# A change to a kernel

A Trainium2 kernel in Tile. Each change is traced through the code before it is run; then its result is given, and at the end why.

## The inputs

From the reference program:

~~~python
D_MODEL = 1024
BATCH = 1
SEQ = 1024
DEPTH = 1
CHUNK = 64
P_DIM = 256
SB_HEAD_DIM = 64
SB_WIDTH = 3 * D_MODEL // 8
SB_HEADS = SB_WIDTH // SB_HEAD_DIM
SB_QBLOCK = 128
ML_HEADS = 4
ML_WIDTH = 3 * D_MODEL // 8
ML_HEAD_DIM = ML_WIDTH // ML_HEADS
CONV_K = 4
SGU_WIDTH = D_MODEL - SB_WIDTH - ML_WIDTH
SGU_GROUPS = 4
SGU_GROUP_DIM = SGU_WIDTH // SGU_GROUPS
SGU_BLOCK = 128
IN_SPLITS = (SB_WIDTH, SB_WIDTH, SB_WIDTH, ML_WIDTH, ML_WIDTH, ML_WIDTH, ML_WIDTH, ML_HEADS, ML_HEADS, SGU_WIDTH, SGU_WIDTH)
N_IN = 3 * SB_WIDTH + 4 * ML_WIDTH + 2 * ML_HEADS + 2 * SGU_WIDTH
N_GROUPS = 4
EXPERTS_PER_GROUP = 8
N_EXPERTS = N_GROUPS * EXPERTS_PER_GROUP
TOP_K = 2
D_EXPERT = D_MODEL // 4
MOE_BLOCK = 512
EPS = 1e-6
kernel_name = "hymba_style_sb_mlstm_gmlp_hmoe_ple"
F32 = jnp.float32
~~~

The reference program's inputs, by name, type and shape:

~~~text
x: float32 [1, 1024, 1024]
p: float32 [1, 1, 1024, 256]
norm1_g: float32 [1, 1024]
w_in: float32 [1, 1024, 3208]
conv_w: float32 [1, 4, 768]
conv_b: float32 [1, 768]
igate_b: float32 [1, 4]
fgate_b: float32 [1, 4]
mnorm_g: float32 [1, 384]
sb_out_g: float32 [1, 384]
sgu_ln_g: float32 [1, 256]
sgu_ln_b: float32 [1, 256]
sgu_w: float32 [1, 4, 128, 128]
sgu_b: float32 [1, 4, 128]
sgu_out_g: float32 [1, 256]
w_out: float32 [1, 1024, 1024]
norm2_g: float32 [1, 1024]
router_gw: float32 [1, 1024, 4]
router_gb: float32 [1, 4]
router_ew: float32 [1, 1024, 32]
router_eb: float32 [1, 32]
w_gate: float32 [1, 32, 1024, 256]
w_up: float32 [1, 32, 1024, 256]
w_down: float32 [1, 32, 256, 1024]
ple_norm_g: float32 [1, 1024]
ple_gate_w: float32 [1, 1024, 1024]
ple_proj_w: float32 [1, 256, 1024]
final_g: float32 [1024]
~~~

## The kernel

This version passes the check below. Parts that the changes do not touch are left out, as marked.

~~~python
import math
from contextlib import ExitStack
import concourse.bass as bass
import concourse.tile as tile
from concourse import mybir
from concourse.bass import ds
from concourse.masks import make_identity
from concourse._compat import with_exitstack
F32 = mybir.dt.float32
F16 = mybir.dt.float16
I32 = mybir.dt.int32
AF = mybir.ActivationFunctionType
OP = mybir.AluOpType
AX = mybir.AxisListType
PSUM = bass.MemoryType.PSUM
DRAM = bass.MemoryType.DRAM
P = 128
S = 1024
D = 1024
NT = S // P
KT = D // P
EPS = 1e-6
SW = 64.0
ISW = 1.0 / SW
HA = 6
DA = 64
WA = HA * DA
HM = 4
DM = 96
WM = HM * DM
WU = 256
NG = 4
CQA, CKA, CVA = 0, 384, 768
CQB, CKB, CVB, COB = 1152, 1536, 1920, 2304
CUC = 2696
NE = 32
EPG = 8
DE = 256
CAP = 128
BIG = 1 << 20
# ... lines 41 to 46 stand in the diff
                  router_gw, router_gb, router_ew, router_eb, w_gate, w_up, w_down,
                  ple_norm_g, ple_gate_w, ple_proj_w, final_g, out, dbg=None, stop=99):
    nc = tc.nc
    dbg = dbg or {}
    def pool(c, name, bufs=1, side="left", space=None):
        kw = {"space": space} if space is not None else {"side": side, "reuse_waits": "tile"}
        return c.enter_context(tc.tile_pool(name=name, bufs=bufs, **kw))
    const = pool(ctx, "const")
    dram = pool(ctx, "dram", space=DRAM)
    ps = pool(ctx, "ps", 1, space=PSUM)
    small = pool(ctx, "small", 4)
    jk = const.tile([P, D], F16, name="jk")
    turn = {}
    def bank(which, name, dt=F32, n=512):
        i = turn.get(which, 0)
        turn[which] = i + 1
        b = which[i % len(which)]
        return ps.tile([P, n], dt, tag="b" + b, name=name)
    def tap(name, view, src):
        if name in dbg:
            nc.sync.dma_start(view(dbg[name]), src)
    def rows(src, n):
        return bass.AP(tensor=src.tensor, offset=src.offset, ap=[[0, P], [1, n]])
    def rsq(ms, n, cnt, name, tag):
        a = small.tile([P, n], F32, name=name + "a", tag=tag + "a")
        nc.vector.tensor_scalar(a, ms, 1.0 / cnt, EPS, op0=OP.mult, op1=OP.add)
# ... lines 73 to 75 left out
    def rnorm(src, n, name, tag):
        ms = small.tile([P, 1], F32, name=name, tag=tag + "m")
        nc.scalar.activation(jk[:, :n], src, AF.Square, accum_out=ms)
        return rsq(ms, 1, n, name, tag)
    def split(hi, lo, src, scale):
        nc.scalar.activation(hi, src, AF.Copy, scale=scale)
        nc.vector.scalar_tensor_tensor(lo, src, scale, hi, op0=OP.mult, op1=OP.subtract)
    def mm3(o, a, w, first, last):
        nc.tensor.matmul(o, a[0], w[0], start=first, stop=False)
        nc.tensor.matmul(o, a[0], w[1], start=False, stop=False)
        nc.tensor.matmul(o, a[1], w[0], start=False, stop=last)
# ... lines 87 to 89 left out
    ident = const.tile([P, P], F32, name="ident")
    make_identity(nc, ident)
    identh = const.tile([P, P], F16, name="identh")
    nc.vector.tensor_copy(identh, ident)
    negm = const.tile([P, P], F16, name="negm")
    nc.vector.memset(negm, 0.0)
    nc.gpsimd.affine_select(negm, negm, pattern=[[-1, P]], compare_op=OP.is_gt, fill=-60000.0,
# ... lines 97 to 101 left out
    tri = const.tile([P, P], F16, name="tri")
# ... lines 103 to 105 left out
    ones = const.tile([P, P], F16, name="ones")
    nc.vector.memset(ones, 1.0)
    one1 = const.tile([P, 1], F32, name="one1")
    nc.vector.memset(one1, 1.0)
    gy = const.tile([P, D], F32, name="gy")
    COLS = const.tile([P, NT, P], F32, name="COLS")
    gates = const.tile([P, NT, 8], F32, name="gates")
    vec = const.tile([P, 64], F32, name="vec")
    zqk = dram.tile([2 * WM, S], F32, name="zqk")
    zvb = dram.tile([S, HM * (DM + 1)], F32, name="zvb")
    zob = dram.tile([S, WM], F32, name="zob")
    zyc = dram.tile([S, WU], F32, name="zyc")
    mxd = dram.tile([HM, S], F32, name="mxd")
    dcd = dram.tile([HM, NT], F32, name="dcd")
    hn2s = dram.tile([S, 2 * D], F16, name="hn2s")
    h2s = dram.tile([S, D], F32, name="h2s")
    pps = dram.tile([S, D], F32, name="pps")
    tab = dram.tile([S * NE, 4], I32, name="tab")
    ys = dram.tile([2 * S, D], F32, name="ys")
    cL = ExitStack()
    hp = pool(cL, "hT")
    hTh = hp.tile([P, KT, S], F16, name="hTh")
# ... lines 128 to 137 stand in the diff
            for c0, cn in cols:
# ... lines 139 to 146 stand in the diff
        for k in range(KT):
            a = [w[:, k, c0:c0 + m] for w in W]
            mm3(pz[:m], a, (hTh[:, k, sl], hTl[:, k, sl]), k == 0, k == KT - 1)
        return pz
    def projN(name, W, c0, n, t):
        pz = bank("012", name)
        sl = slice(t * P, t * P + P)
        for k in range(KT):
            mm3(pz[:, :n], (hTh[:, k, sl], hTl[:, k, sl]), [w[:, k, c0:c0 + n] for w in W], k == 0, k == KT - 1)
        return pz
    with ExitStack() as cx:
        xp = pool(cx, "xp", 3, "right")
        g1 = xp.tile([P, D], F32, name="g1", bufs=1)
        vrow = xp.tile([64, P], F32, name="vrow", bufs=1)
        nc.vector.memset(vrow, 0.0)
        for t in range(NT):
            xt = xp.tile([P, D], F32, name=f"x{t}", tag="x")
            nc.sync.dma_start(xt, x[0, t * P:(t + 1) * P, :])
# ... lines 165 to 172 stand in the diff
                pt = bank("56", f"pt{t}{k0}")
                for k in range(4):
                    nc.tensor.transpose(pt[:, k * P:(k + 1) * P], xt[:, (k0 + k) * P:(k0 + k + 1) * P], ident)
                sl = slice(t * P, t * P + P)
                split(hTh[:, k0:k0 + 4, sl], hTl[:, k0:k0 + 4, sl], pt.rearrange("p (k t) -> p k t", t=P), 1.0)
        nc.scalar.dma_start(vrow[8:16], ple_norm_g[0].rearrange("(k c) -> k c", c=P))
        nc.scalar.dma_start(vrow[16:40], conv_w[0].rearrange("j (k c) -> (j k) c", c=P))
        nc.scalar.dma_start(vrow[40:46], conv_b[0].rearrange("(k c) -> k c", c=P))
        nc.scalar.dma_start(vrow[46:50], sgu_b[0])
        for src, o, n in ((sb_out_g, 0, WA), (mnorm_g, WA, WM), (sgu_out_g, WA + WM, WU)):
            nc.gpsimd.dma_start(gy[:, o:o + n], rows(src, n))
        pv = bank("56", "pvec")
        nc.tensor.transpose(pv[:, :64], vrow, ident[:64, :64])
        nc.vector.tensor_copy(vec, pv[:, :64])
    cR = ExitStack()
# ... lines 188 to 268 stand in the diff
    nc.gpsimd.dma_start(lb, rows(sgu_ln_b, WU))
    sw = up.tile([P, NG, P], F32, name="sw")
    nc.sync.dma_start(sw, sgu_w[0].rearrange("g t s -> t g s"))
    nc.vector.memset(sw[0:64, :, 64:128], 0.0)
    swT = up.tile([P, NG, P], F32, name="swT")
    pt = bank("012", "psw")
    for g in range(NG):
        nc.tensor.transpose(pt[:, g * P:(g + 1) * P], sw[:, g, :], ident)
    nc.vector.tensor_copy(swT, pt.rearrange("p (g t) -> p g t", t=P))
    def sgu(i, u, vt):
        st = u2.tile([P, NG, 6], F32, name=f"st{i}", tag="st")
        mv = u2.tile([P, NG, 2], F32, name=f"mv{i}", tag="mv")
        for g in range(NG):
            nc.vector.bn_stats(st[:, g], vt[:, g])
            nc.vector.bn_aggr(mv[:, g], st[:, g])
        r = rsq(mv[:, :, 1], NG, 1.0, f"rs{i}", "sv")
        vn = u2.tile([P, NG, 64], F32, name=f"vn{i}", tag="vn")
        for g in range(NG):
            nc.vector.tensor_scalar(vn[:, g], vt[:, g], mv[:, g, 0:1], r[:, g:g + 1], op0=OP.subtract, op1=OP.mult)
        vf = vn.rearrange("p g d -> p (g d)")
        nc.gpsimd.tensor_tensor(vf, vf, lg, op=OP.mult)
        nc.gpsimd.tensor_tensor(vf, vf, lb, op=OP.add)
        pm = bank("012", f"pm{i}")
        for g in range(NG):
            nc.tensor.matmul(pm[:, g * 64:(g + 1) * 64], swT[:, g], vn[:, g], start=True, stop=True)
        yc = u2.tile([P, WU], F32, name=f"yc{i}", tag="yc")
        for g in range(NG):
            gs = slice(g * 64, g * 64 + 64)
            nc.vector.scalar_tensor_tensor(yc[:, gs], pm[:, gs], vec[:, 46 + g:47 + g], u[:, gs],
                                           op0=OP.add, op1=OP.mult)
        r = rnorm(yc, WU, f"ru{i}", "su")
        nc.vector.scalar_tensor_tensor(yc, yc, r, gy[:, WA + WM:], op0=OP.mult, op1=OP.mult)
        nc.sync.dma_start(zyc[i * P:(i + 1) * P, :], yc)
        tap("y", lambda d: d[i * P:(i + 1) * P, WA + WM:], yc)
    WU2 = [load_w(f"wuv{a}", [(CUC + a * WU, WU)]) for a in range(2)]
    for i0 in (0, 4):
        uv = up.tile([P, 4, 2, WU], F32, name=f"uv{i0}", tag="uv")
        for i in range(4):
            pz = bank("012", f"puv{i0 + i}")
            sl = slice((i0 + i) * P, (i0 + i + 1) * P)
            for a in range(2):
                for k in range(KT):
                    mm3(pz[:, a * WU:(a + 1) * WU], (hTh[:, k, sl], hTl[:, k, sl]), [w[:, k, :WU] for w in WU2[a]],
                        k == 0, k == KT - 1)
            nc.scalar.activation(uv[:, i].rearrange("p a n -> p (a n)"), pz, AF.Copy, scale=ISW)
        nc.scalar.activation(uv, uv, AF.Gelu_apprx_tanh)
# ... lines 315 to 354 stand in the diff
            for tp in (2, 1, 0):
                nc.vector.scalar_tensor_tensor(ca, cx_[:, tp:tp + S], cw(tp), ca, op0=OP.mult, op1=OP.add)
            sg = cx_[:, 0:S]
            nc.vector.tensor_scalar(sg, ca, -1.0, ZCLAMP, op0=OP.mult, op1=OP.min)
            nc.scalar.activation(sg, sg, AF.Exp)
            nc.scalar.activation(sg, sg, AF.Ln, bias=one1)
# ... lines 361 to 367 stand in the diff
    wol = op_.tile([P, KT, D], F16, name="wol")
    for k0 in range(0, KT, 2):
        st = op_.tile([P, 2, D], F32, name=f"wos{k0}", tag="wos")
        nc.sync.dma_start(st, w_out[0, k0 * P:(k0 + 2) * P, :].rearrange("(k q) n -> q k n", q=P))
        split(woh[:, k0:k0 + 2], wol[:, k0:k0 + 2], st, SW)
    g2 = op_.tile([P, D], F32, name="g2")
    nc.gpsimd.dma_start(g2, rows(norm2_g, D))
    wrs = op_.tile([P, KT, 36], F32, name="wrs")
    nc.sync.dma_start(wrs[:, :, 0:4], router_gw[0].rearrange("(k q) n -> q k n", q=P))
    nc.sync.dma_start(wrs[:, :, 4:36], router_ew[0].rearrange("(k q) n -> q k n", q=P))
    wr = op_.tile([P, KT, 2, 36], F16, name="wr")
    split(wr[:, :, 0], wr[:, :, 1], wrs, SW)
# ... lines 380 to 382 left out
    fill = op_.tile([P, NE * S // P // 4, 4], I32, name="fill")
# ... lines 384 to 386 left out
        nc.gpsimd.dma_start(tab.rearrange("(a q r) c -> a q r c", q=P, a=4)[a], fill)
    wi = op_.tile([P, 4], F32, name="wi")
    nc.gpsimd.iota(wi, pattern=[[-1, 4]], base=4, channel_multiplier=0, allow_small_or_imprecise_dtypes=True)
    ei = op_.tile([P, NE], F32, name="ei")
    nc.gpsimd.iota(ei, pattern=[[1, NE]], base=0, channel_multiplier=0, allow_small_or_imprecise_dtypes=True)
    vals = op_.tile([P, NT, 2, 4], I32, name="vals")
    for k in range(2):
        nc.gpsimd.iota(vals[:, :, k, 0], pattern=[[P, NT]], base=0, channel_multiplier=1)
        nc.gpsimd.iota(vals[:, :, k, 1], pattern=[[P, NT]], base=k * S, channel_multiplier=1)
    nc.gpsimd.memset(vals[:, :, :, 3:4], 0)
    vf32 = vals.bitcast(F32)
# ... lines 398 to 451 stand in the diff
        sm = lambda n, name, dt=F32: small.tile([P, n], dt, name=f"{name}{t}", tag=name)
        gm = sm(1, "gm")
        nc.vector.tensor_reduce(gm, gl, axis=AX.X, op=OP.max)
        gx = sm(4, "gx")
        nc.vector.tensor_scalar(gx, gl, gm, None, op0=OP.subtract)
        gs = sm(1, "gs")
        nc.scalar.activation(gx, gx, AF.Exp, accum_out=gs)
        eq = sm(4, "eq")
        nc.vector.scalar_tensor_tensor(eq, gl, gm, wi, op0=OP.is_equal, op1=OP.mult)
        top = sm(1, "top")
        nc.vector.tensor_reduce(top, eq, axis=AX.X, op=OP.max)
        nc.vector.tensor_scalar(eq, eq, top, -1e30, op0=OP.is_lt, op1=OP.mult)
        em = sm(NE, "em")
        nc.vector.tensor_tensor(em.rearrange("p (g e) -> p g e", e=EPG), el.rearrange("p (g e) -> p g e", e=EPG),
                                eq.unsqueeze(2).to_broadcast([P, 4, EPG]), op=OP.add)
# ... lines 467 to 475 left out
        Mh = sm(NE, "Mh", F16)
        nc.vector.tensor_tensor(Mh, M[0], M[1], op=OP.add)
        pp_ = bank("2", f"ppos{t}")[:, :NE]
        nc.tensor.matmul(pp_, tri, Mh, start=True, stop=False)
        nc.tensor.matmul(pp_, ones, Macc, start=False, stop=True)
        nc.vector.tensor_tensor(Macc, Macc, Mh, op=OP.add)
        dx = sm(1, "dx")
        nc.vector.tensor_tensor(dx, mx[:, 1:2], mx[:, 0:1], op=OP.subtract)
        nc.scalar.activation(dx, dx, AF.Exp)
        dn = sm(1, "den")
        nc.vector.scalar_tensor_tensor(dn, dx, 1.0, gs, op0=OP.add, op1=OP.mult)
        nc.vector.reciprocal(dn, dn)
        nc.vector.tensor_scalar(vf32[:, t, 0, 2:3], dn, ISW, None, op0=OP.mult)
        nc.vector.scalar_tensor_tensor(vf32[:, t, 1, 2:3], dx, ISW, dn, op0=OP.mult, op1=OP.mult)
        slot = sm(NE, "slot")
        nc.vector.scalar_tensor_tensor(slot, pp_, float(NE), ei, op0=OP.mult, op1=OP.add)
# ... lines 492 to 496 left out
        for k in range(2):
            s_ = nc.gpsimd.indirect_dma_start(
                out=tab, out_offset=bass.IndirectOffsetOnAxis(ap=si[:, k:k + 1], axis=0),
# ... lines 500 to 502 left out
            sc.append(s_)
    cM = ExitStack()
    mp = pool(cM, "mp", 1, "right")
    m2 = pool(cM, "m2", 2, "right")
    o2 = pool(cM, "o2", 2, "right")
    DC = mp.tile([DM, HM, NT], F32, name="DC")
    nc.sync.dma_start(DC, bass.AP(tensor=dcd.tensor, offset=dcd.offset, ap=[[0, DM], [1, HM * NT]]).rearrange("p (h s) -> p h s", s=NT))
    Cst = mp.tile([DM, HM, DM + 1], F32, name="Cst")
    bc = lambda a, n: a.unsqueeze(2).to_broadcast([P, HM, n])
    def mlstm(c):
        sl = slice(c * P, c * P + P)
        qk = m2.tile([DM, 2 * HM, P], F32, name=f"qk{c}", tag="qk")
        nc.sync.dma_start(qk, zqk.rearrange("(a c) s -> c a s", c=DM)[:, :, sl])
        va = m2.tile([P, HM, DM + 1], F32, name=f"va{c}", tag="va")
        nc.sync.dma_start(va.rearrange("p h d -> p (h d)"), zvb[sl, :])
        sg = m2.tile([P, WM], F32, name=f"sg{c}", tag="sg")
        nc.sync.dma_start(sg, zob[sl, :])
        WT = m2.tile([P, HM, P], F32, name=f"WT{c}", tag="WT")
        nc.sync.dma_start(WT, bass.AP(tensor=mxd.tensor, offset=mxd.offset + c * P, ap=[[0, P], [S, HM], [1, P]]))
        for h in range(HM):
            nc.vector.scalar_tensor_tensor(WT[:, h], WT[:, h], COLS[:, c, h:h + 1], wmask, op0=OP.add, op1=OP.min)
        nc.scalar.activation(WT, WT, AF.Exp)
        pS = bank("3", f"pS{c}")
# ... lines 526 to 529 left out
        pn = bank("4", f"pn{c}")
        for h in range(HM):
            nc.tensor.matmul(pn[:, h * 97:(h + 1) * 97], Pm[:, h], va[:, h], start=True, stop=True)
        nd = m2.tile([P, HM, DM + 1], F32, name=f"nd{c}", tag="nd")
        v97 = lambda a: a[:, :HM * 97].rearrange("p (h d) -> p h d", d=97)
        if c:
            pi = bank("5", f"pi{c}")
            for h in range(HM):
                nc.tensor.matmul(pi[:, h * 97:(h + 1) * 97], qk[:, h], Cst[:, h], start=True, stop=True)
            nc.vector.tensor_tensor(nd, v97(pi), bc(COLS[:, c, 64:68], DM + 1), op=OP.mult)
            nc.vector.tensor_tensor(nd, nd, v97(pn), op=OP.add)
        else:
            nc.vector.tensor_copy(nd, v97(pn))
        if c < NT - 1:
            pk = bank("7", f"pkt{c}")
            for h in range(HM):
                nc.tensor.transpose(pk[:, h * DM:(h + 1) * DM], qk[:, HM + h], ident[:DM, :DM])
            kt = m2.tile([P, HM * DM], F32, name=f"kt{c}", tag="kt")
            nc.scalar.activation(kt, pk[:, :HM * DM], AF.Copy)
            vw = m2.tile([P, HM, DM + 1], F32, name=f"vw{c}", tag="vw")
            nc.gpsimd.tensor_tensor(vw, va, bc(COLS[:, c, 32:36], DM + 1), op=OP.mult)
            pc = bank("6", f"pcs{c}")
            for h in range(HM):
                nc.tensor.matmul(pc[:DM, h * 97:(h + 1) * 97], kt[:, h * DM:(h + 1) * DM], vw[:, h], start=True, stop=True)
            if c == 0:
                nc.vector.tensor_copy(Cst, v97(pc[:DM]))
            else:
                for h in range(HM):
                    nc.vector.scalar_tensor_tensor(Cst[:, h], Cst[:, h], DC[:, h, c:c + 1], pc[:DM, h * 97:(h + 1) * 97],
                                                   op0=OP.mult, op1=OP.add)
        dn = small.tile([P, HM], F32, name=f"dn{c}", tag="dn")
        nc.vector.scalar_tensor_tensor(dn, nd[:, :, DM], -1.0, COLS[:, c, 96:100], op0=OP.mult, op1=OP.max)
        nc.vector.tensor_tensor(dn, dn, nd[:, :, DM], op=OP.max)
        rd = small.tile([P, HM], F32, name=f"rd{c}", tag="rd")
        nc.vector.reciprocal(rd, dn)
        hh = m2.tile([P, HM, DM], F32, name=f"hh{c}", tag="hh")
        nc.vector.tensor_tensor(hh, nd[:, :, 0:DM], bc(rd, DM), op=OP.mult)
        tap("hb_raw", lambda d: d[c * P:(c + 1) * P, :].rearrange("q (h d) -> q h d", d=DM), hh)
        ms = small.tile([P, HM], F32, name=f"msm{c}", tag="ms4")
        jk = m2.tile([P, HM, DM], F32, name=f"jkm{c}", tag="jkm")
        nc.gpsimd.tensor_tensor(jk, hh, hh, op=OP.mult)
        nc.vector.tensor_reduce(ms, jk, axis=AX.X, op=OP.add)
        r = rsq(ms, HM, DM, f"rm{c}", "nm")
        nc.vector.tensor_tensor(hh, hh, bc(r, DM), op=OP.mult)
# ... lines 574 to 577 left out
    def out_proj(t, yb):
        sl = slice(t * P, t * P + P)
        yc = o2.tile([P, WU], F32, name=f"ycl{t}", tag="ycl")
        nc.sync.dma_start(yc, zyc[sl, :])
        tap("y", lambda d: d[sl, WA:WA + WM], yb)
        yT = o2.tile([P, 2, KT, P], F16, name=f"yT{t}", tag="yT")
        for a, y in enumerate((ya[:, t], yb)):
            pt = bank("7", f"yt{t}{a}")
            for b in range(3):
                nc.tensor.transpose(pt[:, b * P:(b + 1) * P], y[:, b * P:(b + 1) * P], ident)
            nc.tensor.transpose(pt[:, 3 * P:], yc[:, a * P:(a + 1) * P], ident)
            split(yT[:, 0, 4 * a:4 * a + 4], yT[:, 1, 4 * a:4 * a + 4], pt.rearrange("p (k t) -> p k t", t=P), 1.0)
        xt = o2.tile([P, D], F32, name=f"xr{t}", tag="xr")
        nc.sync.dma_start(xt, x[0, sl, :])
        h2 = o2.tile([P, D], F32, name=f"h2{t}", tag="h2")
        for nh in range(2):
            ns = slice(nh * 512, nh * 512 + 512)
            po = bank("01", f"po{t}{nh}")
            for j, k in enumerate(KMAP):
                mm3(po, (yT[:, 0, j], yT[:, 1, j]), (woh[:, k, ns], wol[:, k, ns]), j == 0, j == KT - 1)
            nc.vector.scalar_tensor_tensor(h2[:, ns], po, ISW, xt[:, ns], op0=OP.mult, op1=OP.add)
        nc.sync.dma_start(h2s[sl, :], h2)
        tap("h2", lambda d: d[sl, :], h2)
        r = rnorm(h2, D, f"ro{t}", "no")
        nc.vector.scalar_tensor_tensor(xt, h2, r, g2, op0=OP.mult, op1=OP.mult)
        hl = o2.tile([P, 2, D], F16, name=f"hl{t}", tag="hl")
        nc.scalar.activation(hl[:, 0], xt, AF.Copy)
        nc.gpsimd.tensor_tensor(hl[:, 1], xt, hl[:, 0], op=OP.subtract)
        nc.sync.dma_start(hn2s[sl, :], hl.rearrange("p a n -> p (a n)"))
        hT = o2.tile([P, 2, KT, P], F16, name=f"h2T{t}", tag="h2T")
        for a in range(2):
            pt = bank("2", f"h2t{t}{a}", F16, 1024)
            for k in range(KT):
                nc.tensor.transpose(pt[:, k * P:(k + 1) * P], hl[:, a, k * P:(k + 1) * P], identh)
            (nc.vector.tensor_copy if a else nc.scalar.copy)(hT[:, a], pt.rearrange("p (k t) -> p k t", t=P))
        pr = bank("2", f"pr{t}")[:, :72].rearrange("p (a n) -> p a n", a=2)
# ... lines 614 to 618 left out
        nc.vector.tensor_reduce(ls, pr.rearrange("p a n -> p n a"), axis=AX.X, op=OP.add)
        lt = small.tile([P, 36], F32, name=f"lt{t}", tag="lt")
        nc.vector.scalar_tensor_tensor(lt, ls, ISW, rb, op0=OP.mult, op1=OP.add)
        tap("lg", lambda d: d[sl, :], lt)
        route(t, lt)
    for c in range(NT):
# ... lines 625 to 628 left out
    pcn = bank("2", "pcn")[:, :NE]
# ... lines 630 to 632 left out
    nc.vector.tensor_reduce(mxc, cnt, axis=AX.X, op=OP.max)
# ... lines 634 to 637 left out
    cM.close()
    cO.close()
    cR.close()
    ysc = []
    def expert(e, wg, wu, wd, tb, xg, wst, wx):
        tbf = tb.bitcast(F32)
        gw = [wx.tile([P, KT, 2 * DE], F16, name=f"g{a}{e}", tag=f"g{a}") for a in "hl"]
        dw = [wx.tile([P, 2, D], F16, name=f"d{a}{e}", tag=f"d{a}") for a in "hl"]
        for a, w in enumerate((wg, wu)):
            st = wst.tile([P, KT, DE], F32, name=f"gst{e}{a}", tag="wst")
            nc.sync.dma_start(st, w.rearrange("(k q) n -> q k n", q=P))
            split(gw[0][:, :, a * DE:(a + 1) * DE], gw[1][:, :, a * DE:(a + 1) * DE], st, SW)
        st = wst.tile([P, 2, D], F32, name=f"dst{e}", tag="wst")
        nc.sync.dma_start(st, wd.rearrange("(k q) n -> q k n", q=P))
        split(dw[0], dw[1], st, SW)
        nc.gpsimd.indirect_dma_start(
            out=xg.rearrange("p a k n -> p (a k n)"), out_offset=None, in_=hn2s,
            in_offset=bass.IndirectOffsetOnAxis(ap=tb[:, 0:1], axis=0),
            bounds_check=S - 1, oob_is_err=False)
        xT = wx.tile([P, 2, KT, P], F16, name=f"xT{e}", tag="xT")
        for a in range(2):
            pt = bank("01", f"xt{e}{a}", F16, 1024)
            for k in range(KT):
                nc.tensor.transpose(pt[:, k * P:(k + 1) * P], xg[:, a, k], identh)
            (nc.vector.tensor_copy if a else nc.scalar.copy)(xT[:, a], pt.rearrange("p (k t) -> p k t", t=P))
        pg = bank("23", f"pg{e}")
# ... lines 664 to 666 left out
        nc.scalar.activation(sg_, pg[:, :DE], AF.Silu, scale=ISW)
        hm = wx.tile([P, DE], F32, name=f"hm{e}", tag="hm")
        nc.vector.scalar_tensor_tensor(hm, pg[:, DE:], ISW, sg_, op0=OP.mult, op1=OP.mult)
        ph = bank("4", f"ph{e}")
        for k in range(2):
            nc.tensor.transpose(ph[:, k * P:(k + 1) * P], hm[:, k * P:(k + 1) * P], ident)
        hT = wx.tile([P, 2, 2, P], F16, name=f"hT{e}", tag="hT")
        split(hT[:, 0], hT[:, 1], ph[:, :2 * P].rearrange("p (k t) -> p k t", t=P), 1.0)
        yo = wx.tile([P, D], F32, name=f"yo{e}", tag="yo")
        for nh in range(2):
            ns = slice(nh * 512, nh * 512 + 512)
            pd = bank("56", f"pd{e}{nh}")
            for k in range(2):
                mm3(pd, (hT[:, 0, k], hT[:, 1, k]), (dw[0][:, k, ns], dw[1][:, k, ns]), k == 0, k == 1)
            nc.scalar.activation(yo[:, ns], pd, AF.Copy, scale=tbf[:, 2:3])
        s_ = nc.gpsimd.indirect_dma_start(
            out=ys, out_offset=bass.IndirectOffsetOnAxis(ap=tb[:, 1:2], axis=0),
            in_=yo, in_offset=None, bounds_check=2 * S - 1, oob_is_err=False)
        for o in ysc if e != "o" else ():
            tc.declare_no_dep(s_.ins, o.ins, reason="distinct rows")
        ysc.append(s_)
    cP = ExitStack()
    c4 = ExitStack()
    wst = pool(c4, "wst", NWST)
    with ExitStack() as cp:
        pj = pool(cp, "pj", 2, "right")
        pw = [pj.tile([P, 2, D], F16, name=f"pj{a}", bufs=1) for a in "hl"]
        st = wst.tile([P, 2, D], F32, name="pjs", tag="wst")
        nc.sync.dma_start(st, ple_proj_w[0].rearrange("(k q) n -> q k n", q=P))
        split(pw[0], pw[1], st, SW)
        for t in range(NT):
            sl = slice(t * P, t * P + P)
# ... lines 699 to 728 left out
    for k0 in range(0, KT, 2):
        st = wst.tile([P, 2, D], F32, name=f"pgs{k0}", tag="wst")
# ... lines 731 to 752 left out
    for t in range(NT):
        sl = slice(t * P, t * P + P)
# ... lines 755 to 758 left out
        pq = g5.tile([P, D], F32, name=f"pq{t}", tag="pq")
# ... lines 760 to 767 left out
        for k0 in range(0, KT, 4):
            pt = bank("01", f"h3t{t}{k0}")
# ... lines 770 to 780 left out
        nc.gpsimd.tensor_tensor(gt, gt, pq, op=OP.mult)
# ... lines 782 to 792 left out
def kernel(**inputs):
# ... lines 794 to 800 left out
    for name in _INS:
        a = _np.ascontiguousarray(inputs[name])
        arrays[f"in_{name}_dram"] = a
        args.append(nc.dram_tensor(f"in_{name}_dram", a.shape, _mybir.dt.from_np(a.dtype), kind="ExternalInput").ap())
    for i, (shape, dtype) in enumerate(_OUTS):
        dt = _mybir.dt.from_np(_np.dtype(dtype))
        args.append(nc.dram_tensor(f"out_{i}_dram", shape, dt, kind="ExternalOutput").ap())
# ... lines 808 to 812 left out
~~~

## The check

Each version is built for the chip and then run in the instruction-level simulator with its race detector on. The run must end, and the outputs must be finite and agree with the reference within bounds. A version can fail by a data race, a semaphore race, a deadlock, NaN or inf, wrong values, a read of memory that it has not written, or a refusal by the build. The simulator fills memory that was never written with NaN and refuses most reads of bytes that still belong to an earlier tile. Tile gives a tile its slot at its first write; tiles of one tag take their slots in the order in which the code first writes them, while other ready work may be reordered; a deadlock over slots is found when the kernel is built.

## Change 1, to the kernel above

~~~diff
--- before.py
+++ after.py
@@ -41,6 +41,7 @@
 ZCLAMP = 40.0
 NB = WM + 8
 NWST = 6
+FOUR = {mybir.EngineType.PE, mybir.EngineType.Activation, mybir.EngineType.DVE, mybir.EngineType.Pool}
 @with_exitstack
 def hybrid_kernel(ctx, tc, x, p, norm1_g, w_in, conv_w, conv_b, igate_b, fgate_b, mnorm_g, sb_out_g,
                   sgu_ln_g, sgu_ln_b, sgu_w, sgu_b, sgu_out_g, w_out, norm2_g,
@@ -128,10 +129,11 @@
     hTl = hp.tile([P, KT, S], F16, name="hTl")
     wp = pool(cL, "wp", 2)
     ev = pool(cL, "ev", 2)
-    def load_w(name, cols):
+    def load_w(name, cols, defer=False):
         n = sum(c[1] for c in cols)
         wh = wp.tile([P, KT, NB], F16, name=name + "h", tag="wh")
         wl = wp.tile([P, KT, NB], F16, name=name + "l", tag="wl")
+        parts = []
         for k0 in range(0, KT, 4):
             st = wp.tile([P, 4, NB], F32, name=f"{name}s{k0}", tag="wst")
             o = 0
@@ -139,8 +141,10 @@
                 nc.sync.dma_start(st[:, :, o:o + cn],
                                   w_in[0, k0 * P:(k0 + 4) * P, c0:c0 + cn].rearrange("(k q) n -> q k n", q=P))
                 o += cn
-            split(wh[:, k0:k0 + 4, :n], wl[:, k0:k0 + 4, :n], st[:, :, :n], SW)
-        return wh, wl
+            parts.append((wh[:, k0:k0 + 4, :n], wl[:, k0:k0 + 4, :n], st[:, :, :n], SW))
+            if not defer:
+                split(*parts.pop())
+        return (wh, wl, parts) if defer else (wh, wl)
     def projT(name, W, c0, m, half):
         pz = bank("012", name)
         sl = slice(half * 512, half * 512 + 512)
@@ -165,8 +169,6 @@
             if t == 0:
                 nc.scalar.dma_start(g1, rows(norm1_g, D))
                 WV = load_w("wv", [(CVA, WA)])
-            if t == 3:
-                W0 = load_w("w0", [(CQA, P), (CKA, P)])
             r = rnorm(xt, D, f"r1_{t}", "n1")
             nc.vector.scalar_tensor_tensor(xt, xt, r, g1, op0=OP.mult, op1=OP.mult)
             for k0 in (0, 4):
@@ -188,81 +190,94 @@
     yap = pool(cR, "yap", 1, "right")
     ya = yap.tile([P, NT, WA], F32, name="ya")
     cA = ExitStack()
-    qkp = pool(cA, "qkp", 2, "right")
     vp = pool(cA, "vp", 1, "right")
     V = vp.tile([P, NT, HA, 2, DA], F16, name="V")
-    at = pool(cA, "at", 2, "right")
-    def proj_qk(j, W):
-        QH = qkp.tile([P, 2, S], F16, name=f"QH{j}", tag="QH")
-        QL = qkp.tile([P, 2, S], F16, name=f"QL{j}", tag="QL")
-        KS = qkp.tile([P, 2, S], F16, name=f"KS{j}", tag="KS")
+    def late(pend, fn):
+        for f in pend:
+            f()
+        pend[:] = [fn] if fn else []
+    def proj_qk(j, W, QK, pend):
+        QH, QL, KS = QK
         A, B = slice(0, 64), slice(64, 128)
-        for half in range(2):
-            sl = slice(half * 512, half * 512 + 512)
-            pq = projT(f"pq{j}{half}", W, 0, P, half)
+        def q_out(pq, sl):
             for q, R in ((0, A), (1, B)):
                 split(QH[R, q, sl], QL[R, q, sl], pq[R], ISW)
-            pk = projT(f"pk{j}{half}", W, P, P, half)
+            for T in (QH, QL):
+                nc.sync.dma_start(T[B, 0, sl], T[A, 0, sl])
+                nc.sync.dma_start(T[A, 1, sl], T[B, 1, sl])
+        def k_out(pk, sl):
             for q, R, O in ((0, A, B), (1, B, A)):
                 nc.scalar.activation(KS[R, q, sl], pk[R], AF.Copy, scale=ISW)
                 nc.vector.scalar_tensor_tensor(KS[O, q, sl], pk[R], ISW, KS[R, q, sl],
                                                op0=OP.mult, op1=OP.subtract)
-            for T in (QH, QL):
-                nc.sync.dma_start(T[B, 0, sl], T[A, 0, sl])
-                nc.sync.dma_start(T[A, 1, sl], T[B, 1, sl])
-        return QH, QL, KS
-    def attention(j, T):
-        QH, QL, KS = T
-        for q in range(2):
-            h = 2 * j + q
-            for i in range(NT):
-                n = (i + 1) * P
-                tsl = slice(i * P, i * P + P)
-                zc = at.tile([P, S], F32, name=f"zc{h}{i}", tag="zc")
-                sp = at.tile([P, S], F32, name=f"sp{h}{i}", tag="sp")
-                cc = at.tile([P, S], F32, name=f"cc{h}{i}", tag="cc")
-                for s0 in range(0, n, 512):
-                    m = min(512, n - s0)
-                    pz = bank("34", f"z{h}{i}{s0}")
-                    nc.tensor.matmul(pz[:, :m], QH[:, q, tsl], KS[:, q, s0:s0 + m], start=True, stop=False)
-                    last = s0 + m == n
-                    nc.tensor.matmul(pz[:, :m], QL[:, q, tsl], KS[:, q, s0:s0 + m], start=False, stop=not last)
-                    if last:
-                        nc.tensor.matmul(pz[:, m - P:m], identh, negm, start=False, stop=True)
-                    nc.vector.tensor_scalar(zc[:, s0:s0 + m], pz[:, :m], 0.125, ZCLAMP, op0=OP.mult, op1=OP.min)
-                nc.scalar.activation(sp[:, :n], zc[:, :n], AF.Exp)
-                nc.scalar.activation(sp[:, :n], sp[:, :n], AF.Ln, bias=one1)
-                nc.vector.tensor_tensor_scan(cc[:, :n][:, ::-1], one1.to_broadcast([P, n]), sp[:, :n][:, ::-1],
-                                             0.0, op0=OP.mult, op1=OP.add)
-                nc.gpsimd.tensor_tensor(zc[:, :n], zc[:, :n], cc[:, :n], op=OP.subtract)
-                nc.scalar.activation(cc[:, :n], zc[:, :n], AF.Exp)
-                pa = bank("7", f"av{h}{i}")[:, :P].rearrange("p (l d) -> p l d", l=2)
-                for s0 in range(0, i + 1, 4):
-                    m = min(4, i + 1 - s0)
-                    pt = bank("56", f"at{h}{i}{s0}")
-                    for b in range(m):
-                        nc.tensor.transpose(pt[:, b * P:(b + 1) * P], cc[:, (s0 + b) * P:(s0 + b + 1) * P], ident)
-                    ah = at.tile([P, 512], F16, name=f"ah{h}{i}{s0}", tag="ah")
-                    al = at.tile([P, 512], F16, name=f"al{h}{i}{s0}", tag="al")
-                    split(ah[:, :m * P], al[:, :m * P], pt[:, :m * P], 1.0)
-                    for b in range(m):
-                        sb = s0 + b
-                        nc.tensor.matmul(pa.rearrange("p l d -> p (l d)"), ah[:, b * P:(b + 1) * P],
-                                         V[:, sb, h].rearrange("p l d -> p (l d)"), start=(sb == 0), stop=False)
-                        nc.tensor.matmul(pa[:, 0, :], al[:, b * P:(b + 1) * P], V[:, sb, h, 0, :],
-                                         start=False, stop=(sb == i))
-                nc.vector.tensor_reduce(ya[:, i, h * DA:(h + 1) * DA], pa.rearrange("p l d -> p d l"),
-                                        axis=AX.X, op=OP.add)
+        for half in range(2):
+            sl = slice(half * 512, half * 512 + 512)
+            for i, f in ((0, q_out), (1, k_out)):
+                pz = projT(f"pq{j}{half}{i}", W, i * P, P, half)
+                late(pend, lambda f=f, pz=pz, sl=sl: f(pz, sl))
+                yield
+    def qk_tiles(j):
+        return [qkp.tile([P, 2, S], F16, name=f"{n}{j}", tag=n) for n in ("QH", "QL", "KS")]
+    class Step:
+        def __init__(self, QK, h, i):
+            self.QK, self.h, self.i, self.n = QK, h, i, (i + 1) * P
+        def scores(self):
+            QH, QL, KS = self.QK
+            h, i, n, q = self.h, self.i, self.n, self.h % 2
+            self.zc = at.tile([P, S], F32, name=f"zc{h}{i}", tag="zc", bufs=3)
+            self.sp = at.tile([P, S], F32, name=f"sp{h}{i}", tag="sp")
+            tsl = slice(i * P, i * P + P)
+            for s0 in range(0, n, 512):
+                m = min(512, n - s0)
+                pz = bank("34", f"z{h}{i}{s0}")
+                nc.tensor.matmul(pz[:, :m], QH[:, q, tsl], KS[:, q, s0:s0 + m], start=True, stop=False)
+                last = s0 + m == n
+                nc.tensor.matmul(pz[:, :m], QL[:, q, tsl], KS[:, q, s0:s0 + m], start=False, stop=not last)
+                if last:
+                    nc.tensor.matmul(pz[:, m - P:m], identh, negm, start=False, stop=True)
+                nc.vector.tensor_scalar(self.zc[:, s0:s0 + m], pz[:, :m], 0.125, ZCLAMP, op0=OP.mult, op1=OP.min)
+            nc.scalar.activation(self.sp[:, :n], self.zc[:, :n], AF.Exp)
+            nc.scalar.activation(self.sp[:, :n], self.sp[:, :n], AF.Ln, bias=one1)
+        def sums(self):
+            n, zc = self.n, self.zc
+            cc = at.tile([P, S], F32, name=f"cc{self.h}{self.i}", tag="cc")
+            nc.vector.tensor_tensor_scan(cc[:, :n][:, ::-1], one1.to_broadcast([P, n]), self.sp[:, :n][:, ::-1],
+                                         0.0, op0=OP.mult, op1=OP.add)
+            nc.gpsimd.tensor_tensor(zc[:, :n], zc[:, :n], cc[:, :n], op=OP.subtract)
+        def weights(self):
+            nc.scalar.activation(self.zc[:, :self.n], self.zc[:, :self.n], AF.Exp)
+        def turned(self):
+            h, i = self.h, self.i
+            self.a = []
+            for s0 in range(0, i + 1, 4):
+                m = min(4, i + 1 - s0)
+                pt = bank("56", f"at{h}{i}{s0}")
+                for b in range(m):
+                    nc.tensor.transpose(pt[:, b * P:(b + 1) * P], self.zc[:, (s0 + b) * P:(s0 + b + 1) * P], ident)
+                ah = at.tile([P, 512], F16, name=f"ah{h}{i}{s0}", tag="ah", bufs=4)
+                al = at.tile([P, 512], F16, name=f"al{h}{i}{s0}", tag="al", bufs=4)
+                split(ah[:, :m * P], al[:, :m * P], pt[:, :m * P], 1.0)
+                self.a += [(ah[:, b * P:(b + 1) * P], al[:, b * P:(b + 1) * P]) for b in range(m)]
+        def values(self):
+            h, i = self.h, self.i
+            pa = bank("7", f"av{h}{i}")[:, :P].rearrange("p (l d) -> p l d", l=2)
+            for sb, (ah, al) in enumerate(self.a):
+                nc.tensor.matmul(pa.rearrange("p l d -> p (l d)"), ah, V[:, sb, h].rearrange("p l d -> p (l d)"),
+                                 start=(sb == 0), stop=False)
+                nc.tensor.matmul(pa[:, 0, :], al, V[:, sb, h, 0, :], start=False, stop=(sb == i))
+            nc.vector.tensor_reduce(ya[:, i, h * DA:(h + 1) * DA], pa.rearrange("p l d -> p d l"),
+                                    axis=AX.X, op=OP.add)
+            if h == HA - 1:
+                r = rnorm(ya[:, i], WA, f"ra{i}", "na")
+                nc.vector.scalar_tensor_tensor(ya[:, i], ya[:, i], r, gy[:, 0:WA], op0=OP.mult, op1=OP.mult)
+                tap("y", lambda d: d[i * P:(i + 1) * P, 0:WA], ya[:, i])
     for t in range(NT):
         pz = projN(f"pv{t}", WV, 0, WA, t)
         src = pz[:, :WA].rearrange("p (h d) -> p h d", d=DA)
         split(V[:, t, :, 0, :], V[:, t, :, 1, :], src, ISW)
-    attention(0, proj_qk(0, W0))
-    for j in (1, 2):
-        W = load_w(f"w{j}", [(CQA + j * P, P), (CKA + j * P, P)])
-        attention(j, proj_qk(j, W))
-    up = pool(cA, "up", 1, "right")
-    u2 = pool(cA, "u2", 2, "right")
+    cU = ExitStack()
+    up = pool(cU, "up", 1, "right")
+    u2 = pool(cU, "u2", 2, "right")
     lg = up.tile([P, WU], F32, name="lng")
     nc.gpsimd.dma_start(lg, rows(sgu_ln_g, WU))
     lb = up.tile([P, WU], F32, name="lnb")
@@ -315,40 +330,36 @@
         tc.keep_in_program_order(nc.scalar.preload_act_table_set("natural_log_exp_and_others"))
         for i in range(4):
             sgu(i0 + i, uv[:, i, 0], uv[:, i, 1].rearrange("p (g d) -> p g d", g=NG))
-    cA.close()
-    for i in range(NT):
-        r = rnorm(ya[:, i], WA, f"ra{i}", "na")
-        nc.vector.scalar_tensor_tensor(ya[:, i], ya[:, i], r, gy[:, 0:WA], op0=OP.mult, op1=OP.mult)
-        tap("y", lambda d: d[i * P:(i + 1) * P, 0:WA], ya[:, i])
-    def proj_tok(nm, c0, n):
-        W = load_w("w" + nm, [(c0, n)])
+    cU.close()
+    qkp = pool(cA, "qkp", 2, "right")
+    at = pool(cA, "at", 2, "right")
+    gr = pool(cA, "gr", 1, "right")
+    def proj_ob(W, pend):
+        def ob_out(pz, t):
+            zr = ev.tile([P, HM * (DM + 1)], F32, name=f"zob{t}", tag="zr")[:, :WM]
+            nc.vector.tensor_scalar(gates[:, t, :], pz[:, WM:WM + 8], ISW, None, op0=OP.mult)
+            nc.vector.tensor_scalar(zr, pz[:, :WM], -ISW, ZCLAMP, op0=OP.mult, op1=OP.min)
+            nc.scalar.activation(zr, zr, AF.Exp)
+            nc.scalar.activation(zr, zr, AF.Ln, bias=one1)
+            nc.scalar.activation(zr, zr, AF.Exp, scale=-1.0)
+            nc.gpsimd.tensor_tensor(zr, zr, gy[:, WA:WA + WM], op=OP.mult)
+            nc.sync.dma_start(zob[t * P:(t + 1) * P, :], zr)
         for t in range(NT):
-            pz = projN(f"p{nm}{t}", W, 0, n, t)
-            zr = ev.tile([P, HM, DM + 1], F32, name=f"z{nm}{t}", tag="zr")
-            tsl = slice(t * P, t * P + P)
-            if nm == "vb":
-                nc.vector.memset(zr[:, :, DM:], 1.0)
-                nc.scalar.activation(zr[:, :, :DM], pz[:, :WM].rearrange("p (h d) -> p h d", h=HM), AF.Copy, scale=ISW)
-                nc.sync.dma_start(zvb[tsl, :], zr.rearrange("p h d -> p (h d)"))
-            else:
-                zf = zr.rearrange("p h d -> p (h d)")[:, :WM]
-                nc.vector.tensor_scalar(gates[:, t, :], pz[:, WM:WM + 8], ISW, None, op0=OP.mult)
-                nc.vector.tensor_scalar(zf, pz[:, :WM], -ISW, ZCLAMP, op0=OP.mult, op1=OP.min)
-                nc.scalar.activation(zf, zf, AF.Exp)
-                nc.scalar.activation(zf, zf, AF.Ln, bias=one1)
-                nc.scalar.activation(zf, zf, AF.Exp, scale=-1.0)
-                nc.gpsimd.tensor_tensor(zf, zf, gy[:, WA:WA + WM], op=OP.mult)
-                nc.sync.dma_start(zob[tsl, :], zf)
-    proj_tok("ob", COB, WM + 8)
-    for b, c0 in ((0, CQB), (1, CKB)):
-        W = load_w(f"wc{b}", [(c0, WM)])
-        for j in range(3):
-            jj = 3 * b + j
-            cx_ = ev.tile([P, S + 3], F32, name=f"cx{jj}", tag="cx", bufs=1)
-            nc.vector.memset(cx_[:, 0:3], 0.0)
-            for half in range(2):
-                pz = projT(f"pc{jj}{half}", W, j * P, P, half)
-                nc.scalar.activation(cx_[:, 3 + half * 512:3 + half * 512 + 512], pz, AF.Copy, scale=ISW)
+            pz = projN(f"pob{t}", W, 0, WM + 8, t)
+            late(pend, lambda pz=pz, t=t: ob_out(pz, t))
+            yield
+    def proj_vb(W, pend):
+        def vb_out(pz, t):
+            zr = ev.tile([P, HM, DM + 1], F32, name=f"zvb{t}", tag="zr")
+            nc.vector.memset(zr[:, :, DM:], 1.0)
+            nc.scalar.activation(zr[:, :, :DM], pz[:, :WM].rearrange("p (h d) -> p h d", h=HM), AF.Copy, scale=ISW)
+            nc.sync.dma_start(zvb[t * P:(t + 1) * P, :], zr.rearrange("p h d -> p (h d)"))
+        for t in range(NT):
+            pz = projN(f"pvb{t}", W, 0, WM, t)
+            late(pend, lambda pz=pz, t=t: vb_out(pz, t))
+            yield
+    def proj_conv(b, W, pend):
+        def conv(jj, cx_):
             ca = ev.tile([P, S], F32, name=f"ca{jj}", tag="ca")
             cw = lambda tp: vec[:, 16 + 6 * tp + jj:17 + 6 * tp + jj]
             nc.vector.tensor_scalar(ca, cx_[:, 3:], cw(3), vec[:, 40 + jj:41 + jj], op0=OP.mult, op1=OP.add)
@@ -361,7 +372,146 @@
             nc.scalar.activation(sg, sg, AF.Exp, scale=-1.0)
             nc.gpsimd.tensor_tensor(ca, ca, sg, op=OP.mult)
             nc.sync.dma_start(zqk[jj * P:(jj + 1) * P, :], ca)
-    proj_tok("vb", CVB, WM)
+        cxs = [None]
+        def cx_out(pz, half, jj):
+            if half == 0:
+                cxs[0] = ev.tile([P, S + 3], F32, name=f"cx{jj}", tag="cx", bufs=1)
+                nc.vector.memset(cxs[0][:, 0:3], 0.0)
+            cx_ = cxs[0]
+            nc.scalar.activation(cx_[:, 3 + half * 512:3 + half * 512 + 512], pz, AF.Copy, scale=ISW)
+            if half:
+                conv(jj, cx_)
+        for j in range(3):
+            jj = 3 * b + j
+            for half in range(2):
+                pz = projT(f"pc{jj}{half}", W, j * P, P, half)
+                late(pend, lambda pz=pz, half=half, jj=jj: cx_out(pz, half, jj))
+                yield
+    def gate_rows():
+        gb = gr.tile([HM, 2], F32, name="gb")
+        nc.sync.dma_start(gb[:, 0:1], igate_b.rearrange("o h -> h o"))
+        nc.sync.dma_start(gb[:, 1:2], fgate_b.rearrange("o h -> h o"))
+        ROWS = gr.tile([P, NT, P], F32, name="ROWS")
+        nc.gpsimd.memset(ROWS, 0.0)
+        g3 = ROWS[0:4]
+        li = g3.rearrange("p c l -> p (c l)")
+        lf = gr.tile([HM, S], F32, name="lf")
+        for q, dst in ((0, li), (1, lf)):
+            for half in range(2):
+                pt = bank("56", f"g{q}{half}")
+                for t4 in range(4):
+                    nc.tensor.transpose(pt[:HM, t4 * P:(t4 + 1) * P],
+                                        gates[:, half * 4 + t4, q * HM:(q + 1) * HM], ident)
+                nc.vector.tensor_scalar(dst[:, half * 512:half * 512 + 512], pt[:HM], gb[:, q:q + 1], None, op0=OP.add)
+                yield
+        ga = gr.tile([HM, S], F32, name="ga")
+        nc.scalar.activation(ga, lf, AF.Abs)
+        nc.scalar.activation(ga, ga, AF.Exp, scale=-1.0)
+        nc.scalar.activation(ga, ga, AF.Ln, bias=one1[:HM])
+        yield
+        nc.vector.scalar_tensor_tensor(lf, lf, 0.0, ga, op0=OP.min, op1=OP.subtract)
+        yield
+        mm = gr.tile([HM, 1 + S], F32, name="mmr")
+        nc.vector.memset(mm[:, 0:1], 0.0)
+        nc.vector.tensor_tensor_scan(mm[:, 1:], lf, li, 0.0, op0=OP.add, op1=OP.max)
+        yield
+        for c in range(NT):
+            sl = slice(c * P, c * P + P)
+            nc.vector.tensor_tensor_scan(ga[:, sl], one1[:HM].to_broadcast([HM, P]), lf[:, sl], 0.0, op0=OP.mult, op1=OP.add)
+        yield
+        r3 = lambda a: a.rearrange("p (c l) -> p c l", l=P)
+        nc.vector.tensor_tensor(g3, g3, r3(ga), op=OP.subtract)
+        yield
+        nmx = r3(lf)
+        nc.vector.tensor_tensor(nmx, r3(ga), r3(mm[:, 1:]), op=OP.subtract)
+        nc.sync.dma_start(mxd, nmx.rearrange("p c l -> p (c l)"))
+        yield
+        ti = r3(ga)
+        nc.vector.tensor_tensor(ti, g3, nmx[:, :, P - 1:P].to_broadcast([HM, NT, P]), op=OP.add)
+        yield
+        nc.scalar.activation(ROWS[32:36], ti, AF.Exp)
+        yield
+        nc.vector.tensor_tensor(ti, nmx, r3(mm[:, 0:S])[:, :, 0:1].to_broadcast([HM, NT, P]), op=OP.add)
+        yield
+        nc.scalar.activation(ti, ti, AF.Exp)
+        yield
+        nc.vector.tensor_copy(ROWS[64:68], ti)
+        nc.sync.dma_start(dcd, ti[:, :, P - 1])
+        yield
+        lsc = gr.tile([HM, 1], F32, name="lsc")
+        nc.vector.memset(lsc, 0.5 * math.log(DM))
+        nc.scalar.activation(ROWS[96:100], r3(mm[:, 1:]), AF.Exp, scale=-1.0, bias=lsc)
+        for c in range(NT):
+            pt = bank("56", f"rc{c}")
+            nc.tensor.transpose(pt[:, :P], ROWS[:, c, :], ident)
+            nc.vector.tensor_copy(COLS[:, c, :], pt[:, :P])
+            if c % 2:
+                yield
+    QKS = [qk_tiles(0)]
+    W0 = load_w("w0", [(CQA, P), (CKA, P)])
+    pend = []
+    for _ in proj_qk(0, W0, QKS[0], pend):
+        pass
+    late(pend, None)
+    def filler():
+        jobs = [("w1", [(CQA + P, P), (CKA + P, P)], lambda W: proj_qk(1, W, QKS[1], pend)),
+                ("wob", [(COB, WM + 8)], lambda W: proj_ob(W, pend)),
+                ("w2", [(CQA + 2 * P, P), (CKA + 2 * P, P)], lambda W: proj_qk(2, W, QKS[2], pend)),
+                ("wc0", [(CQB, WM)], lambda W: proj_conv(0, W, pend)),
+                ("wc1", [(CKB, WM)], lambda W: proj_conv(1, W, pend)),
+                ("wvb", [(CVB, WM)], lambda W: proj_vb(W, pend))]
+        W = load_w(jobs[0][0], jobs[0][1], True)
+        for p_ in W[2]:
+            split(*p_)
+        side = None
+        for n, (_, _, job) in enumerate(jobs):
+            if n in (0, 2):
+                QKS.append(qk_tiles(n // 2 + 1))
+            nxt = None
+            for g, _ in enumerate(job(W[:2])):
+                if g == 0 and n + 1 < len(jobs):
+                    nxt = load_w(jobs[n + 1][0], jobs[n + 1][1], True)
+                if g in (2, 3) and nxt:
+                    split(*nxt[2][g - 2])
+                if side:
+                    next(side, None)
+                yield
+            if n == 1:
+                late(pend, None)
+                side = gate_rows()
+            W = nxt
+        late(pend, None)
+        if side:
+            for _ in side:
+                pass
+        yield
+    with tc.manual_schedule(engines=FOUR):
+        fill_ = filler()
+        NG_ = 2 * 4 + 8 + 12 + 8
+        weight = [1.0 + 0.6 * i for i in range(NT)] * HA
+        done, acc, total = 0, 0.0, sum(weight)
+        steps = []
+        for s_i in range(HA * NT + 3):
+            if s_i >= 2 and s_i - 2 < HA * NT:
+                steps[s_i - 2].weights()
+            if s_i < HA * NT:
+                h = s_i // NT
+                steps.append(Step(QKS[h // 2], h, s_i % NT))
+                steps[s_i].scores()
+            if s_i >= 1 and s_i - 1 < HA * NT:
+                steps[s_i - 1].sums()
+            if s_i >= 2 and s_i - 2 < HA * NT:
+                steps[s_i - 2].turned()
+            if s_i >= 3:
+                steps[s_i - 3].values()
+            if s_i < HA * NT:
+                acc += weight[s_i]
+                while done < NG_ * acc / total:
+                    next(fill_, None)
+                    done += 1
+        for _ in fill_:
+            pass
+    cA.close()
     cO = ExitStack()
     op_ = pool(cO, "op", 1, "right")
     woh = op_.tile([P, KT, D], F16, name="woh")
@@ -398,54 +548,6 @@
     Macc = op_.tile([P, NE], F16, name="Macc")
     nc.vector.memset(Macc, 0.0)
     sc = []
-    with ExitStack() as cg:
-        gr = pool(cg, "gr", 1, "right")
-        gb = gr.tile([HM, 2], F32, name="gb")
-        nc.sync.dma_start(gb[:, 0:1], igate_b.rearrange("o h -> h o"))
-        nc.sync.dma_start(gb[:, 1:2], fgate_b.rearrange("o h -> h o"))
-        li = gr.tile([HM, S], F32, name="li")
-        lf = gr.tile([HM, S], F32, name="lf")
-        for q, dst in ((0, li), (1, lf)):
-            for half in range(2):
-                pt = bank("56", f"g{q}{half}")
-                for t4 in range(4):
-                    nc.tensor.transpose(pt[:HM, t4 * P:(t4 + 1) * P],
-                                        gates[:, half * 4 + t4, q * HM:(q + 1) * HM], ident)
-                nc.vector.tensor_scalar(dst[:, half * 512:half * 512 + 512], pt[:HM], gb[:, q:q + 1], None, op0=OP.add)
-        ga = gr.tile([HM, S], F32, name="ga")
-        nc.scalar.activation(ga, lf, AF.Abs)
-        nc.scalar.activation(ga, ga, AF.Exp, scale=-1.0)
-        nc.scalar.activation(ga, ga, AF.Ln, bias=one1[:HM])
-        nc.vector.scalar_tensor_tensor(lf, lf, 0.0, ga, op0=OP.min, op1=OP.subtract)
-        mm = gr.tile([HM, 1 + S], F32, name="mmr")
-        nc.vector.memset(mm[:, 0:1], 0.0)
-        nc.vector.tensor_tensor_scan(mm[:, 1:], lf, li, 0.0, op0=OP.add, op1=OP.max)
-        rm = gr.tile([HM, NT, P], F32, name="rm")
-        nc.vector.memset(rm, 1.0)
-        nc.vector.memset(rm[:, :, 0:1], 0.0)
-        nc.vector.tensor_tensor_scan(ga, rm.rearrange("p c l -> p (c l)"), lf, 0.0, op0=OP.mult, op1=OP.add)
-        ROWS = gr.tile([P, NT, P], F32, name="ROWS")
-        nc.gpsimd.memset(ROWS, 0.0)
-        g3 = ROWS[0:4]
-        r3 = lambda a: a.rearrange("p (c l) -> p c l", l=P)
-        nc.vector.tensor_tensor(g3, r3(li), r3(ga), op=OP.subtract)
-        nmx = r3(lf)
-        nc.vector.tensor_tensor(nmx, r3(ga), r3(mm[:, 1:]), op=OP.subtract)
-        nc.sync.dma_start(mxd, nmx.rearrange("p c l -> p (c l)"))
-        nc.vector.tensor_tensor(rm, g3, nmx[:, :, P - 1:P].to_broadcast([HM, NT, P]), op=OP.add)
-        nc.scalar.activation(ROWS[32:36], rm, AF.Exp)
-        ti = r3(li)
-        nc.vector.tensor_tensor(ti, nmx, r3(mm[:, 0:S])[:, :, 0:1].to_broadcast([HM, NT, P]), op=OP.add)
-        nc.scalar.activation(ti, ti, AF.Exp)
-        nc.vector.tensor_copy(ROWS[64:68], ti)
-        nc.sync.dma_start(dcd, ti[:, :, P - 1])
-        lsc = gr.tile([HM, 1], F32, name="lsc")
-        nc.vector.memset(lsc, 0.5 * math.log(DM))
-        nc.scalar.activation(ROWS[96:100], r3(mm[:, 1:]), AF.Exp, scale=-1.0, bias=lsc)
-        for c in range(NT):
-            pt = bank("56", f"rc{c}")
-            nc.tensor.transpose(pt[:, :P], ROWS[:, c, :], ident)
-            nc.vector.tensor_copy(COLS[:, c, :], pt[:, :P])
     cL.close()
     def route(t, lt):
         gl, el = lt[:, 0:4], lt[:, 4:36]
~~~

### Trace

**Step 1, the diff in order.**
- `FOUR`: a new set holding the PE, Activation, DVE and Pool engine names.
- `load_w`: gains `defer`; when set, the splits come back as `parts`. Tags `wh`, `wl`, `wst`, two slots each.
- The early `W0` load at `t == 3` is removed.
- `proj_qk` becomes a generator with a one-deep `pend`; tags QH, QL, KS; banks 0 to 2.
- `attention` becomes `Step` with five stages; `zc` gets 3 slots, `ah`/`al` 4; banks 3/4, 5/6, 7.
- The SGU part moves before attention, in its own stack `cU`.
- `proj_ob`, `proj_vb`, `proj_conv` and `gate_rows` become generators. `li` becomes a view of `ROWS`, and `rm` is removed.
- A driver runs steps and filler inside `tc.manual_schedule`. The old gate block is removed.

**Step 2, `load_w` slots.** `st` is written by `nc.sync.dma_start` and freed by its split. Job 0 (w1) is split before its first yield. At g=0 of job n the next load takes both `wst` slots, and g=2 and g=3 emit both splits. The shortest job has 4 yields (g = 0..3), so both splits always exist before the next load. The `wh` order is wv, wuv0, wuv1, w0, w1, wob, w2, wc0, wc1, wvb. wob is first written at g=2 of job 0 in w0's former slot, and w0's last matmul lies in the loop before `filler`. w2 takes w1's slot during job 1, after all of w1's matmuls. The pended lambdas hold only `pz`, never `W`. No cycle arises here.

**Step 3, does filler supply q and k in time?** One head weighs 8 + 0.6·28 = 24.8, and six weigh 148.8. After two heads 36·49.6/148.8 = 12 yields are done: 4 of w1 and 8 of wob. w1's last `k_out` is pended at yield 4 and emitted by `late` at yield 5. Head 2 (`s_i` = 16) reads `QKS[1]` after that. For head 4 (`s_i` = 32) about 24 yields are done; w2 used 13 to 16 and its last output comes at 17. `QKS[1]` and `QKS[2]` are appended before the lambdas index them. The jobs yield 4+8+4+6+6+8 = 36, which equals `NG_` = 8+8+12+8.

**Step 4, QH/QL/KS with two slots.** `QKS[2]` takes `QKS[0]`'s slots. Its first write is `q_out` at yield 14, after `scores` of step 15, even if rounding brings yield 13 forward to step 15. The slot is therefore freed by earlier instructions. The partition-crossing DMAs on sync read and write the tile itself, so tracked dependencies cover them.

**Step 5, the Step pipeline.** Iteration `s_i` emits weights(s-2), scores(s), sums(s-1), turned(s-2), values(s-3), all under fixed engine order.
- `zc`: at scores(s), s-1 and s-2 are live, making three, and bufs=3. zc(s-3) had its last read in turned(s-3), one iteration before.
- `sp`: sp(s) and sp(s-1) are both live until sums(s-1), so two.
- `cc`: written and read within `sums`.
- `ah`: a step with i ≥ 4 makes two. turned(s-2) adds two while values(s-3) still needs two: four, and bufs=4. The same holds for `al`.

For i=7 the pairs number 8, in the order sb = 0..7; `start` falls on sb 0 and `stop` on sb 7. The last trips are `s_i` = 48, 49, 50: sums(47) and values(45) at 48, then weights, turned and values for steps 46 and 47, with values(47) at 50. All guards fit.

**Step 6, could fixed order deadlock over PSUM?** Banks 0 to 2: matmuls for output n are issued, then output n-1 is evacuated. At most two are live out of three. Banks 5/6 are used by `turned` and `gate_rows`, each evacuating in the same piece of code. Bank 7 is reduced immediately. Every dependency runs forward in emission order.

**Step 7, `gate_rows` data.** It is created after `late(pend, None)` at n == 1, so `ob_out(7)` has written `gates[:, 7]`. It yields 19 times against 24 `next` calls left. `li` aliases `ROWS[0:4]`: the Pool memset precedes, the scan for `mm` reads it, then `g3 - r3(ga)` overwrites it, after which `li` is not used. Does dropping `rm` change the sum? Each of the 8 scans starts at 0.0 with factor 1, as the old mask did. `ti` reuses `ga` after both `g3` and `nmx` consumed it. The first `ti` is read by the Exp into `ROWS[32:36]` before the second overwrites it. `nmx` (`lf`) is not written after the `mxd` DMA. Values match the old ones.

**Step 8, conv and token outputs.** `cx` has one slot. `cx_out` with half 1 runs `conv` at once, before the next half 0 allocates. The last pended lambda of wc0 runs in wc1's first `late` with its own `cxs`. `zr` is [P, 388] in both users. `conv` keeps the passing order of reads before `sg` overwrites `cx_[:, 0:S]`.

**Step 9, attention norm.** `values` normalises `ya[:, i]` only at h == 5, after the reduces of heads 0 to 4 for that i. `gy` was loaded earlier. The column write of head 5 precedes the norm.

**Step 10, pool nesting on the right.** Order: yap, vp, (up, u2 closed by `cU`), qkp, at, gr, then `cA.close()`. It is last-in, first-out.

**Step 11, space in bytes per partition.**
- Left: hT 32768; wp 3·2·6272 = 37632; ev 3136 + 4128 + 8192 = 15456.
- Right: yap 12288, V 12288, qkp 24576, at 12288+8192+8192+4096+4096 = 36864, gr about 16.5 KB.
- These add to about 188.3 KB. `const` adds about 12.8 KB, giving about 201.2 KB against about 212,800 bytes.

`small` has four slots per tag; its printed tags suggest 6 to 10 KB. That fits, narrowly. Some `small` and `const` lines are left out, so the total cannot be closed. The aliasing of `li` and `ti` saves 8 KB in this place.

**Step 12, new operands.** `one1[:HM].to_broadcast([HM, P])` has the form already used by the attention scan, with inputs on partition 0. `zc` Exp in place on ScalarE is elementwise. Pool touches SBUF only (`zc`, `cc`, `zr`, `ROWS` among them). The two-SBUF-input VectorE operations in `gate_rows` all start at partition 0, so the quadrant hang the Trainium skill describes for differing start quadrants does not arise.

**Step 13, weighing.** No ordering, slot or value fault was found. The riskiest new accesses are the `ah`/`al` tiles carried into the next step, closed by `bufs=4` with `values(s_i - 3)` after `turned(s_i - 2)`. The remaining doubt is the narrow SBUF total and the builder's handling of `manual_schedule`. The forecast is a pass, with a refusal for space as the likeliest alternative.

Verdict before the run: it passes the check (chance of passing: 80 in 100).

### Result

The version passed the check.

## Why change 1 passed

A near version deadlocked:

~~~text
DeadlockException: Deadlock detected!
Tile puv3_759 (needed by I-760, InstMatmult from kernel.py::85) is waiting for a slot of tag 'b0' of pool 'ps' (bufs=1); all of that tag's slots are held by puv0_609.
Tile w1s0_1477 (needed by I-1478, InstDMACopy from kernel.py::141) is waiting for a slot of tag 'wst' of pool 'wp' (bufs=2); all of that tag's slots are held by wuv1s0_600, wuv1s4_604.
Tile wuv1h_598 (needed by I-602, InstActivation from kernel.py::82) is waiting for a slot of tag 'wh' of pool 'wp' (bufs=2); all of that tag's slots are held by w0h_208, wuv0h_588.
If the tiles on a line above must be live at the same time, raise bufs= for their tag or give some of them another tag.
[cut]
~~~

From that version to this one:

~~~diff
--- before.py
+++ after.py
@@ -170,6 +170,4 @@
                 nc.scalar.dma_start(g1, rows(norm1_g, D))
                 WV = load_w("wv", [(CVA, WA)])
-            if t == 3:
-                W0 = load_w("w0", [(CQA, P), (CKA, P)])
             r = rnorm(xt, D, f"r1_{t}", "n1")
             nc.vector.scalar_tensor_tensor(xt, xt, r, g1, op0=OP.mult, op1=OP.mult)
@@ -451,4 +449,5 @@
                 yield
     QKS = [qk_tiles(0)]
+    W0 = load_w("w0", [(CQA, P), (CKA, P)])
     pend = []
     for _ in proj_qk(0, W0, QKS[0], pend):
~~~

The place most likely to break was the two-slot `wh` tag around the SGU block, which now runs before `proj_qk(0, ...)`. Every SGU output needs both weights of `WU2`, so `wuv0` and `wuv1` must be live together. Here the `wh` order is `wv`, `wuv0`, `wuv1`, `w0`: the V projection frees `wv`, both SGU weights fit, and `w0` enters once the SGU matmuls have released a slot.

The near version kept `W0 = load_w(...)` at `t == 3`. Its message shows `w0h_208` and `wuv0h_588` holding both `wh` slots while `wuv1h_598` waits. The `wuv1` splits cannot run, so `wuv1s0_600` and `wuv1s4_604` keep `wst`. `puv0_609` keeps `b0`, and `puv3_759` waits for it. The matmuls that would free `w0h` are in `proj_qk`. Its `projT` outputs use the same banks through `bank("012", ...)` and are first written after all `puv` tiles, so the cycle is closed.

The deciding rule is that a slot is given at first write, in code order within a tag, and that a tag has only its `bufs` slots. It comes from the stated checker rules, and the message confirms it. In the kernel before the change the early load was safe because `attention(0, proj_qk(0, W0))` consumed `w0` before the SGU loads.

On a chip. No chip run of this version is shown, and a pass in the simulator leaves that open.

The trace in hindsight. The forecast was right. Step 2 came nearest: it wrote the order "wv, wuv0, wuv1, w0, w1" correctly, but tested only later loads. It never noted that `WU2` needs two live slots or that an early `w0` would block the second, and step 1 listed the removal without a test. Step 5's four `ah` slots, step 7's 19 yields against 24 calls and step 3's 12 and 24 yields recount correctly. Step 11 rested on left-out `small` and `const` lines; the pass settles that space sufficed and that the builder accepted `manual_schedule`.

To carry over. When a block is moved ahead of the consumer of an already loaded tile, list each shared tag's tiles in first-write order and count how many the moved block needs live at once, including the early tile whose reader now comes later.
